# A change to a kernel

A Trainium2 kernel in Tile for eight cores. Each change is traced through the code before it is run; then its result is given, and at the end why.

## The inputs

From the reference program:

~~~python
D_MODEL = 1024
BATCH = 1
SEQ = 1024
DEPTH = 2
GRID_W = 64
CTX_LEN = 256
HEAD_DIM = 64
N_HEADS_TOTAL = D_MODEL // HEAD_DIM
A_HEADS = N_HEADS_TOTAL // 2
A_KV_HEADS = A_HEADS // 4
A_REP = A_HEADS // A_KV_HEADS
B_HEADS = N_HEADS_TOTAL // 4
C_HEADS = N_HEADS_TOTAL // 4
DIFF_DIM = HEAD_DIM // 2
WIN_H_MAX = 8
WIN_W = 16
Q_BLOCK = 128
FFN_DIM = ((8 * D_MODEL // 3 + 127) // 128) * 128
ROPE_THETA = 10000.0
EPS = 1e-6
IN_SIZES = (A_HEADS * HEAD_DIM, A_KV_HEADS * HEAD_DIM, A_KV_HEADS * HEAD_DIM,
            B_HEADS * HEAD_DIM, B_HEADS * HEAD_DIM, B_HEADS * HEAD_DIM,
            C_HEADS * HEAD_DIM, C_HEADS * HEAD_DIM, C_HEADS * HEAD_DIM)
IN_COLS = A_HEADS * HEAD_DIM + 2 * A_KV_HEADS * HEAD_DIM + 3 * B_HEADS * HEAD_DIM + 3 * C_HEADS * HEAD_DIM
kernel_name = "hybrid_gqa_natten_diffattn_convffn_prefix"
_drawn_inputs = setup_float32
def setup_float32(seed: int = 0) -> dict:
    key = jax.random.key(0)
    ks = jax.random.split(key, 26)
    D = D_MODEL
    def nrm(k, shape, s):
        return jax.random.normal(k, shape, jnp.float32) * s
    return {
        "x": nrm(ks[0], (BATCH, SEQ, D), 1.0),
        "c": nrm(ks[1], (BATCH, D), 1.0),
        "ctx": nrm(ks[2], (BATCH, CTX_LEN, D), 1.0),
        "c_ctx": nrm(ks[3], (D,), 1.0),
        "w_ada": nrm(ks[4], (DEPTH, D, 6 * D), 0.5 * D ** -0.5),
        "b_ada": nrm(ks[5], (DEPTH, 6 * D), 0.01),
        "g_norm1": 1.0 + nrm(ks[6], (DEPTH, D), 0.01),
        "w_in": nrm(ks[7], (DEPTH, D, IN_COLS), D ** -0.5),
        "gq_a": 1.0 + nrm(ks[8], (DEPTH, HEAD_DIM), 0.01),
        "gk_a": 1.0 + nrm(ks[9], (DEPTH, HEAD_DIM), 0.01),
        "gq_b": 1.0 + nrm(ks[10], (DEPTH, HEAD_DIM), 0.01),
        "gk_b": 1.0 + nrm(ks[11], (DEPTH, HEAD_DIM), 0.01),
        "rpb_b": nrm(ks[12], (DEPTH, B_HEADS, 2 * WIN_H_MAX - 1, 2 * WIN_W - 1), 0.02),
        "gq_c": 1.0 + nrm(ks[13], (DEPTH, DIFF_DIM), 0.01),
        "gk_c": 1.0 + nrm(ks[14], (DEPTH, DIFF_DIM), 0.01),
        "lambda_q1": nrm(ks[15], (DEPTH, DIFF_DIM), 0.1),
        "lambda_k1": nrm(ks[16], (DEPTH, DIFF_DIM), 0.1),
        "lambda_q2": nrm(ks[17], (DEPTH, DIFF_DIM), 0.1),
        "lambda_k2": nrm(ks[18], (DEPTH, DIFF_DIM), 0.1),
        "g_subln": 1.0 + nrm(ks[19], (DEPTH, 2 * DIFF_DIM), 0.01),
        "w_out": nrm(ks[20], (DEPTH, D, D), D ** -0.5),
        "g_norm2": 1.0 + nrm(ks[21], (DEPTH, D), 0.01),
        "w_up": nrm(ks[22], (DEPTH, D, 2 * FFN_DIM), D ** -0.5),
        "conv_w": nrm(ks[23], (DEPTH, 3, 2 * FFN_DIM), 3 ** -0.5),
        "conv_b": nrm(ks[24], (DEPTH, 2 * FFN_DIM), 0.01),
        "w_down": nrm(ks[25], (DEPTH, FFN_DIM, D), FFN_DIM ** -0.5),
    }
def setup_float32(seed=0):
    import zlib
    import numpy as np
    out = dict(_drawn_inputs(seed))
    spreads = {}
    factors = {'b_ada': 3.761,
     'g_norm1': 8.0,
     'gq_a': 8.0,
     'gk_a': 8.0,
     'gq_b': 8.0,
     'gk_b': 8.0,
     'rpb_b': 30.382,
     'gq_c': 8.0,
     'gk_c': 8.0,
     'lambda_q1': 8.0,
     'lambda_k1': 8.0,
     'lambda_q2': 8.0,
     'lambda_k2': 8.0,
     'g_subln': 42.158,
     'g_norm2': 8.0,
     'conv_b': 8.0}
    for name, (base, spread) in spreads.items():
        noise = np.random.default_rng([zlib.crc32(name.encode()), seed]).standard_normal(out[name].shape)
        drawn = base * np.exp(spread * noise) if base else spread * noise
        out[name] = __import__('jax').numpy.asarray(drawn.astype(out[name].dtype))
    for name, factor in factors.items():
        out[name] = (out[name] * factor).astype(out[name].dtype)
    return out
def setup_inputs():
    return {k: jnp.asarray(v).astype(jnp.bfloat16) for k, v in setup_float32(0).items()}
~~~

## The kernel

This version passes the check below. Parts that the changes do not touch are left out, as marked.

~~~python
import math
import numpy as np
import concourse.bass as bass
from concourse import mybir
BF = mybir.dt.bfloat16
F16 = mybir.dt.float16
F32 = mybir.dt.float32
ACTF = mybir.ActivationFunctionType
ALU = mybir.AluOpType
AX = mybir.AxisListType
ET = mybir.EngineType
GRP = [list(range(8))]
ALL = ("core_a", "core_b", "hbm")
EPS = 1e-6
P = 128
NT = 160
FFT = 22
# ... lines 18 to 43 left out
def _mask_table():
    m = np.full((8, 128, 640), -1e30, np.float32)
    for p in range(8):
        r0 = 2 * _win_start(p)
        for q in range(128):
            r, c = 2 * p + q // 64, q % 64
            rs = min(max(r - 4, 0), 8)
            cs = min(max(c - 8, 0), 48)
            for kr in range(rs, rs + 8):
                j = kr - r0
                assert 0 <= j < 10
                m[p, q, j * 64 + cs:j * 64 + cs + 16] = 0.0
# ... lines 56 to 59 left out
def kernel(tc, ins, outs):
    nc = tc.nc
    V, S, G, T = nc.vector, nc.scalar, nc.gpsimd, nc.tensor
# ... lines 63 to 81 left out
    with ExitStack() as es:
        cp = es.enter_context(tc.sbuf_pool(name="cst", bufs=1))
        ar = es.enter_context(tc.sbuf_pool(name="ar", bufs=1))
        wk = es.enter_context(tc.sbuf_pool(name="wk", bufs=1))
        pp = es.enter_context(tc.psum_pool(name="ps", bufs=1))
        dr = es.enter_context(tc.tile_pool(name="dr", bufs=1, space=bass.MemoryType.DRAM))
        def pt(name="pt"):
            return pp.tile([P, 512], F32, name=name, tag="t", bufs=6)
        def po(name="po"):
            return pp.tile([P, 512], F32, name=name, tag="o", bufs=2)
        def aft(a, b):
            tc.add_manual_dep(a.ins, b.ins.name, mybir.DependencyInfo(mybir.DependencyClass.Sync, mybir.DependencyReason.DATA), reason="load order")
        def mm(out, lhsT, rhs, start=True, stop=True):
            return T.matmul(out, lhsT=lhsT, rhs=rhs, start=start, stop=stop)
        def order(a, b):
            tc.add_manual_dep(a.ins, b.ins.name, mybir.DependencyInfo(mybir.DependencyClass.NoSync, mybir.DependencyReason.DATA), reason="table order")
# ... lines 98 to 101 left out
        rowA = cp.tile([28, 128], BF, name="rowA")
        rowB = cp.tile([44, 128], BF, name="rowB")
        cbft = cp.tile([P, 384], BF, name="cbft")
        c16t = cp.tile([P, 1280], F16, name="c16t")
        nc.sync.dma_start(out=rowA[0:8], in_=ins["c"][0, :].rearrange("(k f) -> k f", f=128))
        nc.scalar.dma_start(out=rowA[8:16], in_=ins["c_ctx"][:].rearrange("(k f) -> k f", f=128))
        nc.scalar.dma_start(out=rowA[16:28], in_=ins["b_ada"][:, :].rearrange("l (k f) -> (l k) f", f=128))
        nc.scalar.dma_start(out=cbft[:], in_=d_cbf[:, :])
        wada = [ar.tile([P, 8, 768], BF, name="wada0", offset=40960)]
        nc.sync.dma_start(out=wada[0][:], in_=ins["w_ada"][0].rearrange("(k p) n -> p k n", p=P))
        xin = ar.tile([P, 1024], BF, name="xin", offset=65536)
        nc.sync.dma_start(out=xin[:], in_=ins["x"][0])
        cin = ar.tile([32, 1024], BF, name="cin", offset=67584)
        nc.sync.dma_start(out=cin[:], in_=ins["ctx"][0])
        nc.scalar.dma_start(out=c16t[:], in_=d_c16[:, :])
        tload = S.preload_act_table_set(LNEXP)
        for nm, r, n in (("g_norm1", 0, 16), ("g_norm2", 16, 16)):
            nc.gpsimd.dma_start(out=rowB[r:r + n], in_=ins[nm][:, :].rearrange("l (k f) -> (l k) f", f=128))
        GR = {}
        r = 32
        for nm, d in (("gq_a", 64), ("gk_a", 64), ("gq_b", 64), ("gk_b", 64), ("gq_c", 32), ("gk_c", 32)):
            GR[nm] = r
# ... lines 124 to 135 stand in the diff
        win = {}
        pid = nc.sync.partition_id()
        rope = cp.tile([P, 4, NT], F32, name="rope")
        nc.sync.dma_start(out=rope[:], in_=d_rope[bass.ds(pid, 1)].rearrange("o p a t -> (o p) a t"))
        ident16 = c16t[:, 0:128]
        b64, b32 = c16t[:, 128:256], c16t[:, 256:384]
        identb, onesb, flipb = cbft[:, 0:128], cbft[:, 128:256], cbft[:, 256:384]
        def sel(i, b):
            o = 384 + i * 224 + b * 32
            return c16t[:, o:o + 96]
        ones32 = cp.tile([P, 128], F32, name="ones32")
        G.memset(ones32[:], 1.0)
        mp64 = [cp.tile([P, 4, 65], F16, name="mp64_%d" % i) for i in range(2)]
        mp96 = [cp.tile([P, 4, 97], F16, name="mp96_%d" % i) for i in range(2)]
        mpx64 = cp.tile([P, 3, 65], F16, name="mpx64")
        mpx96 = cp.tile([P, 2, 97], F16, name="mpx96")
        for t in mp64 + mp96 + [mpx64, mpx96]:
            G.memset(t[:], 0.0)
        kABm = cp.tile([P, 6, NT], F16, name="kABm")
        G.memset(kABm[64:128], 1.0)
        kCm = cp.tile([P, 8, NT], F16, name="kCm")
        G.memset(kCm[96:128], 1.0)
        vm = cp.tile([P, 10, 66], F16, name="vm")
        G.memset(vm[:], 1.0)
        vcm = cp.tile([32, 10, 66], F16, name="vcm")
        G.memset(vcm[:], 1.0)
        hal = cp.tile([P, 10, 8, 4], F16, name="hal")
        G.memset(hal[:], 0.0)
        QA = cp.tile([P, 8, NT], F16, name="QA")
        QB = cp.tile([P, 4, NT], F16, name="QB")
        QC = cp.tile([P, 8, NT], F16, name="QC")
# ... lines 167 to 171 left out
        tp = pp.tile([P, 1024], BF, name="tpv", tag="t", bufs=6)
# ... lines 173 to 175 left out
        for hf in range(2):
            tp = pp.tile([P, 4, 256], BF, name="tpx", tag="t", bufs=6)
# ... lines 178 to 185 left out
        V.tensor_scalar(se[:], se[:], 1.0, None, op0=ALU.add)
        V.reciprocal(se[:], se[:])
        V.tensor_tensor(sc0[:], vecA[:, 0:16], se[:], ALU.mult)
        mv = cp.tile([P, 8, 4], F16, name="mv")
# ... lines 190 to 193 left out
        def modulation(l):
            ps = pt("psm")
            for j in range(6):
                for k in range(8):
                    mm(ps[:, j * 4:j * 4 + 4], wada[l][:, k, j * 128:(j + 1) * 128], mv[:, k, :], k == 0, k == 7)
            pm = cp.tile([P, 6, 2], F32, name="pm%d" % l)
            psv = ps[:, 0:24].rearrange("p (j s) -> p j s", s=4)
            pa = cp.tile([P, 6, 2], F32, name="pa%d" % l)
            V.tensor_tensor(pa[:], psv[:, :, 0:2], vecA[:, 16 + 6 * l:22 + 6 * l].unsqueeze(2).to_broadcast([P, 6, 2]), ALU.add)
            V.tensor_tensor(pm[:], psv[:, :, 2:4], pa[:], ALU.add)
            return pm
        def mod_bcast(l, pm):
            mod = cp.tile([P, 8, 12], F32, name="mod%d" % l)
            with tc.collective(replica_groups=GRP, shared_outs=[mod[:]], sems=1) as cc:
                inc = cc.remote_dma_broadcast_einops(mod[:], pm[:].rearrange("p j s -> p (j s)"), remote_sem=cc.sems[0], repeat="R p f -> S p R f")
                cc.wait_inc(cc.sems[0], inc, acquire=[mod[:]])
                tr = cc.triggers[-1]
            mods.append(mod[:].rearrange("p r (j s) -> p (r j) s", s=2))
            return tr
        tr0 = mod_bcast(0, modulation(0))
        load_win(0, win, ("akv", "bkv", "ckv", "qa", "bq", "cq"), tr0)
        gq = {}
        gsc = cp.tile([P, 12], F32, name="gsc")
        tp = pp.tile([P, 1024], BF, name="tpw", tag="t", bufs=6)
        T.transpose(tp[:, 0:44], rowB[:], identb[0:44, 0:44])
        V.tensor_copy(vec[:], tp[:, 0:44])
        for j, (nm, sc) in enumerate((("gq_a", 0.125), ("gk_a", 1.0), ("gq_b", 0.125), ("gk_b", 1.0), ("gq_c", 32 ** -0.5), ("gk_c", 1.0))):
            V.tensor_scalar(gsc[:, 2 * j:2 * j + 2], vec[:, GR[nm]:GR[nm] + 2], sc, None, op0=ALU.mult)
            for l in range(2):
                gq[nm, l] = gsc[:, 2 * j + l:2 * j + l + 1]
        lrow = cp.tile([1, 384], BF, name="lrow")
        for j, nm in enumerate(("lambda_q1", "lambda_k1", "lambda_q2", "lambda_k2")):
            nc.gpsimd.dma_start(out=lrow[0:1, 0:256].rearrange("o (l j d) -> o l j d", l=2, d=32)[:, :, j, :], in_=ins[nm][:, :].unsqueeze(0))
        nc.gpsimd.dma_start(out=lrow[0:1, 256:384], in_=ins["g_subln"][:, :].rearrange("l d -> (l d)").unsqueeze(0))
# ... lines 228 to 239 left out
        R = dr.tile([4232], BF, name="R")
# ... lines 241 to 247 left out
        def load_raw(l):
            bt = wk.tile([P, 4, 10, 64], BF, name="braw%d" % l, tag="braw")
            for i in range(2):
                off = (r0s - pid) * 62 + (256 + l * 1860 + (7 - i) * 31 + 15 - 63)
# ... lines 252 to 267 left out
        ps = pt("psl")
# ... lines 269 to 286 left out
        def new_bias(l):
            biases.append(wk.tile([P, 4, 640], BF, name="bias%d" % l, tag="bias"))
        def build_bias(l, h):
            rawv = braw[l][:, h].rearrange("p j c -> p (j c)")
            dst = biases[l][:, h, :]
            for a, b in ((0, 512), (512, 640)):
                ps = pt("psb")
# ... lines 294 to 299 left out
        class Norm:
# ... lines 301 to 306 left out
            def scales(self):
                l, c0 = self.l, self.c0
# ... lines 309 to 311 left out
            def square(self, m0, n=1):
                S.activation(self.sq[:, m0:m0 + n, :self.W], xT[:, m0:m0 + n, :self.W], ACTF.Square)
            def summed(self, m):
                mm(self.ps[:, :self.W], onesb, self.sq[:, m, :self.W], m == 0, m == 7)
            def rstd(self):
                W = self.W
# ... lines 318 to 328 left out
            def apply(self, out, ox, oc, lo=None):
                W = self.W
# ... lines 331 to 362 left out
        nrm = None
        for l in range(2):
            last = l == 1
            W = 128 if last else NT
# ... lines 367 to 370 left out
            if nrm is None:
                nrm = Norm(0, 1, NT)
# ... lines 373 to 390 left out
            class Heads:
# ... lines 392 to 396 left out
                def proj(self, tiles, uselo=False):
                    Wn = self.Wn
                    for part in range(2 if uselo else 1):
                        hx = (h16, hlo)[part]
                        for j, (w, cs) in tiles:
                            for k in range(8):
                                mm(self.pv[:, j, :Wn], w[:, k, cs:cs + 128], hx[:, k, :Wn], self.first, j == self.n - 1 and k == 7 and part == uselo)
                                self.first = False
                def square(self):
                    n, Wn = self.n, self.Wn
                    self.sq = wk.tile([P, 3, NT], F16, name="sqh", tag="sqh", bufs=2)
                    S.activation(self.sq[:, 0:n, :Wn], self.pv[:, 0:n, :Wn], ACTF.Square, scale=1.0 / 16)
                def stat(self):
                    n, Wn = self.n, self.Wn
                    self.sv = pt("ss")[:, 0:480].rearrange("p (n t) -> p n t", t=NT)
                    mm(self.sv[:, 0:n, :Wn], self.blk, self.sq[:, 0:n, :Wn])
                    rs = self.rs = wk.tile([P, 3, NT], F32, name="rsh", tag="rsh", bufs=2)
                    S.activation(rs[:, 0:n, :Wn], self.sv[:, 0:n, :Wn], ACTF.Ln, bias=epst[:])
                    S.activation(rs[:, 0:n, :Wn], rs[:, 0:n, :Wn], ACTF.Exp, scale=-0.5)
                def rope(self, j0, n, g, which):
                    Wn = self.Wn
                    qn = wk.tile([P, 3, NT], F32, name="qn", tag="qn", bufs=2)
                    V.scalar_tensor_tensor(out=qn[:, 0:n, :Wn], in0=self.pv[:, j0:j0 + n, :Wn], scalar=g, in1=self.rs[:, j0:j0 + n, :Wn], op0=ALU.mult, op1=ALU.mult)
                    shf = wk.tile([P, 3, NT], F32, name="shf", tag="shf", bufs=2)
                    V.stream_shuffle(out=shf[:, 0:n, :Wn], in_=qn[:, 0:n, :Wn], mask=[i ^ 1 for i in range(32)])
                    t2 = wk.tile([P, 3, NT], F32, name="t2", tag="t2", bufs=2)
                    G.tensor_tensor(t2[:, 0:n, :Wn], shf[:, 0:n, :Wn], rope[:, which + 1, :Wn].unsqueeze(1).to_broadcast([P, n, Wn]), ALU.mult)
                    V.tensor_tensor(qn[:, 0:n, :Wn], qn[:, 0:n, :Wn], rope[:, which, :Wn].unsqueeze(1).to_broadcast([P, n, Wn]), ALU.mult)
                    return qn, t2
                def do_A(self, j0, n, g, dest, head0, between=None):
                    Wn = self.Wn
                    qn, t2 = self.rope(j0, n, g, 0)
                    if between is not None:
                        between()
                    for par in range(2):
                        sl = slice(64 * par, 64 * par + 64)
                        V.tensor_tensor(dest[0:64, head0 + par:head0 + 2 * n:2, :Wn], qn[sl, 0:n, :Wn], t2[sl, 0:n, :Wn], ALU.add)
                def do_B(self, j0, n, g, dest, head0):
                    Wn = self.Wn
                    for par in range(2):
                        sl = slice(64 * par, 64 * par + 64)
                        V.scalar_tensor_tensor(out=dest[0:64, head0 + par:head0 + 2 * n:2, :Wn], in0=self.pv[sl, j0:j0 + n, :Wn], scalar=g[sl], in1=self.rs[sl, j0:j0 + n, :Wn], op0=ALU.mult, op1=ALU.mult)
                def do_C1(self, g):
                    Wn = self.Wn
                    qn, t2 = self.rope(0, 2, g, 2)
                    V.tensor_tensor(qn[:, 0:2, :Wn], qn[:, 0:2, :Wn], t2[:, 0:2, :Wn], ALU.add)
                    hi = self.hi = wk.tile([P, 2, NT], F16, name="chi", tag="chi", bufs=2)
                    S.copy(hi[:, :, :Wn], qn[:, 0:2, :Wn])
                    lw = self.lw = wk.tile([P, 2, NT], F16, name="clo", tag="clo", bufs=2)
                    V.tensor_tensor(lw[:, :, :Wn], qn[:, 0:2, :Wn], hi[:, :, :Wn], ALU.subtract)
                def do_C2(self, dest, hb, lb):
                    Wn = self.Wn
                    for m0, n in ((0, 3), (3, 3), (6, 2)):
                        ps = pt("psc")
                        for m in range(m0, m0 + n):
                            c0 = (m - m0) * NT
                            mm(ps[0:96, c0:c0 + Wn], sel(m % 4, hb), self.hi[:, m // 4, :Wn], True, False)
                            mm(ps[0:96, c0:c0 + Wn], sel(m % 4, lb), self.lw[:, m // 4, :Wn], False, True)
                        src = ps[0:96, 0:480].rearrange("p (n t) -> p n t", t=NT)[:, 0:n, :Wn]
# ... lines 456 to 459 left out
            def vproj(vt, a, b, np_, part):
                ps = pt("pv")
                if part == 0:
                    for (w, cs, c0, n) in ((win["akv"], 128, 0, 128), (win["bkv"], 256, 128, 256)):
                        for k in range(8):
                            mm(ps[0:np_, c0:c0 + n], h16[:, k, a:b], w[:, k, cs:cs + n], k == 0, k == 7)
                    S.copy(vt[0:np_, 0:6, 0:64], ps[0:np_, 0:384].rearrange("p (n d) -> p n d", d=64))
                else:
                    for k in range(8):
                        mm(ps[0:np_, 0:256], h16[:, k, a:b], win["ckv"][:, k, 256:512], k == 0, k == 7)
                    S.copy(vt[0:np_, 6:10, 0:64], ps[0:np_, 0:256].rearrange("p (n d) -> p n d", d=64))
            wi = win
            gath = tc.collective(replica_groups=GRP, shared_outs=[kABf, kCf, vr[:], vcr[:]], sems=4)
            gc = gath.__enter__()
            gw, gtr = [], []
            def send(o, m):
                i = len(gw)
                gw.append((i, gc.remote_dma_broadcast_einops(o, m, remote_sem=gc.sems[i], repeat="R p f -> S p R f"), o))
                gtr.append(gc.triggers[-1])
            ka = Heads(3, NT, b64)
            ka.proj(((0, (wi["akv"], 0)), (1, (wi["bkv"], 0)), (2, (wi["bkv"], 128))))
            ka.square()
# ... lines 482 to 484 left out
            ka.do_A(0, 1, gq["gk_a", l], kABm, 0, lambda: ka.do_B(1, 2, gq["gk_b", l], kABm, 2))
            send(kABf, kABm[:].rearrange("p h t -> p (h t)"))
            send(vr[:], vm[:].rearrange("p n d -> p (n d)"))
            kc = Heads(2, NT, b32)
            kc.proj(((0, (wi["ckv"], 0)), (1, (wi["ckv"], 128))), lo)
            kc.square()
            vproj(vcm, 128, 160, 32, 0)
            kc.stat()
            vproj(vcm, 128, 160, 32, 1)
            send(vcr[:], vcm[:].rearrange("p n d -> p (n d)"))
# ... lines 495 to 506 stand in the diff
            kc.do_C2(kCm, 3, 4)
            send(kCf, kCm[:].rearrange("p h t -> p (h t)"))
            for i, inc, o in gw:
                gc.wait_inc(gc.sems[i], inc, acquire=[o])
            gath.__exit__(None, None, None)
            trig = gtr[-1]
            q1 = Heads(3, W, b64)
            q1.proj(((0, (wi["qa"], 384)), (1, (wi["bq"], 0))))
            q0.stat()
            q1.proj(((2, (wi["bq"], 128)),))
            q1.square()
# ... lines 518 to 520 left out
            for q4 in range(4):
                nc.sync.dma_start(out=vct[32 * q4:32 * q4 + 32], in_=vcr[:, q4:8:4, :])
            for s in range(2):
                src = ins["w_out"][l].rearrange("(a s h f) n -> s f a h n", a=2, s=2, h=4)[s]
                for a in (0, 1):
                    d = nc.sync.dma_start(out=wo[64 * s:64 * s + 64, 4 * a:4 * a + 4, :], in_=src[:, a])
                    aft(d, trig)
            load_wu(0)
            if l == 0:
                wada.append(ar.tile([P, 8, 768], BF, name="wada1", offset=28672))
                nc.sync.dma_start(out=wada[1][:], in_=ins["w_ada"][1].rearrange("(k p) n -> p k n", p=P))
# ... lines 532 to 537 stand in the diff
            O16 = wk.tile([P, 8 * NT], F16, name="O16", tag="sq8")[:, 0:1024].rearrange("p (k s d) -> p k s d", k=8, s=2)
            oc = wk.tile([P, 4, 64], F32, name="oc", tag="oc")
            xA = kABx[:].rearrange("p h r t -> p h (r t)")
            xC = kCx[:].rearrange("p h r t -> p h (r t)")
            def subln(ocv, dst):
                sq = wk.tile([P, 4, 64], F32, name="sqo", tag="sqo")
                n = ocv.shape[1]
                G.tensor_tensor(sq[:, 0:n], ocv, ocv, ALU.mult)
                rr = wk.tile([P, 4], F32, name="rr", tag="rr")
                V.tensor_reduce(out=rr[:, 0:n], in_=sq[:, 0:n], axis=AX.X, op=ALU.add)
                S.activation(rr[:, 0:n], rr[:, 0:n], ACTF.Ln, scale=1.0 / 64, bias=epst[:])
                S.activation(rr[:, 0:n], rr[:, 0:n], ACTF.Exp, scale=-0.5)
                G.tensor_tensor(sq[:, 0:n], ocv, rr[:, 0:n].unsqueeze(2).to_broadcast([P, n, 64]), ALU.mult)
                G.tensor_tensor(dst, sq[:, 0:n], gsubs[l][:].unsqueeze(1).to_broadcast([P, n, 64]), ALU.mult)
            class Quad:
                def __init__(self, ty, g, idx):
                    self.ty, self.g = ty, g
                    self.D = 96 if ty == "C" else 64
                    self.R = P
# ... lines 557 to 581 left out
                def M(self, u):
                    D, ty, Kr = self.D, self.ty, self.Kr
                    if u == 0:
                        self.nm = wk.tile([P, 4, 3], F32, name="nm", tag="nm", bufs=3)
                    nm = self.nm
                    qx = self.Q[:, self.q0 + u, 0:128]
                    if ty == "B":
                        sx = pt("sx")
                        mm(sx[:], identb, bias[:, u, 0:512], True, False)
                        mm(sx[:], qx, Kr[:, bass.ds(rv, 4), 2 + u, 0:128], False, True)
                        V.tensor_reduce(out=nm[:, u, 0:1], in_=sx[:], axis=AX.X, op=ALU.max, negate=True)
                        sx = pt("sx")
                        mm(sx[:, 0:128], identb, bias[:, u, 512:640], True, False)
                        mm(sx[:, 0:128], qx, Kr[:, bass.ds(rv + 4, 1), 2 + u, 0:128], False, True)
                        mm(sx[:, 128:384], qx, xA[:, 2 + u, :])
                        V.tensor_reduce(out=nm[:, u, 1:2], in_=sx[:, 0:384], axis=AX.X, op=ALU.max, negate=True)
                    else:
                        ki = self.kidx(u)
                        for hf in range(2):
                            sx = pt("sx")
                            mm(sx[:], qx, Kr[:, 4 * hf:4 * hf + 4, ki, 0:128])
                            V.tensor_reduce(out=nm[:, u, hf:hf + 1], in_=sx[:], axis=AX.X, op=ALU.max, negate=True)
                        if u % 2 == 1:
                            sc_ = pt("sc")
                            for v in (u - 1, u):
                                mm(sc_[:, (v % 2) * 256:(v % 2) * 256 + 256], self.Q[:, self.q0 + v, 0:128], self.Kx[:, self.kidx(v), :])
                            V.tensor_reduce(out=nm[:, u - 1:u + 1, 2], in_=sc_[:].rearrange("p (a b) -> p a b", a=2), axis=AX.X, op=ALU.max, negate=True)
                    if u == 3:
                        n = 2 if ty == "B" else 3
                        V.tensor_reduce(out=self.mp[:, :, D], in_=nm[:, :, 0:n], axis=AX.X, op=ALU.min)
                def Mfin(self):
                    D = self.D
                    mr = pt("mr")
                    for u in range(4):
                        mm(mr[0:D + 1, u * 128:(u + 1) * 128], self.mp[:, u, :], ident16)
                    S.copy(self.Q[D:D + 1, self.q0:self.q0 + 4, 0:128], mr[D:D + 1, :].rearrange("p (u t) -> p u t", u=4))
                def E(self, kt):
                    D, Q, q0, ty = self.D, self.Q, self.q0, self.ty
                    st = pt("st")
                    if ty == "A":
                        mm(st[:], self.kt_ap(0, kt), Q[:, q0:q0 + 4, 0:128])
                    else:
                        for u in range(4):
                            w = ty == "B" and kt < self.nkx
                            mm(st[:, u * 128:(u + 1) * 128], self.kt_ap(u, kt), Q[:, q0 + u, 0:128], True, not w)
                            if w:
                                mm(st[:, u * 128:(u + 1) * 128], bias[:, u, kt * 128:(kt + 1) * 128], identb, False, True)
                    pe = wk.tile([P, 512], F16, name="pe", tag="pe", bufs=12)
# ... lines 630 to 651 left out
            class CtxQuad:
# ... lines 653 to 658 left out
                def M(self, i):
# ... lines 660 to 666 left out
                    elif i == 1:
                        sA = pt("sA")
                        for g in range(2):
                            mm(sA[:, g * 256:(g + 1) * 256], self.qax[0:64, g, :], xA[0:64, g, :])
                        V.tensor_reduce(out=nx[:, 0:2], in_=sA[:].rearrange("p (a b) -> p a b", a=2), axis=AX.X, op=ALU.max, negate=True)
                    else:
                        sC = pt("sC")
                        for h in range(4):
                            for m in range(2):
                                mm(sC[32 * h:32 * h + 32, m * 256:(m + 1) * 256], QC[0:96, 2 * h + m, 128:160], xC[0:96, 2 * h + m, :])
# ... lines 677 to 679 left out
                def Mfin(self):
                    mr = pt("mrc")
                    for j in range(3):
                        mm(mr[0:65, j * 128:(j + 1) * 128], mpx64[:, j, :], ident16)
                    S.copy(QA[64:65, :, 128:160], mr[64:65, 0:256].rearrange("p (u t) -> p u t", t=32))
                    S.copy(QB[64:65, :, 128:160], mr[64:65, 256:384].rearrange("p (u t) -> p u t", t=32))
                    mr = pt("mrd")
                    for j in range(2):
                        mm(mr[0:97, j * 128:(j + 1) * 128], mpx96[:, j, :], ident16)
                    for j in range(2):
                        S.copy(QC[96:97, j:8:2, 128:160], mr[96:97, j * 128:(j + 1) * 128].rearrange("p (u t) -> p u t", t=32))
                def E(self, set_):
                    st = pt("stc")
                    for c in range(2):
                        rk = slice(128 * c, 128 * c + 128)
                        if set_ < 2:
                            mm(st[:, c * 128:(c + 1) * 128], xA[:, set_, rk], QA[:, 4 * set_:4 * set_ + 4, 128:160])
                        else:
                            for h in range(4):
                                o_ = st[:, c * 128 + 32 * h:c * 128 + 32 * h + 32]
                                if set_ == 2:
                                    mm(o_, xA[:, 2 + h, rk], QB[:, h, 128:160])
                                else:
                                    m = 2 * h + set_ - 3
                                    mm(o_, xC[:, m, rk], QC[:, m, 128:160])
                    S.activation(self.pc[:, set_].rearrange("p c t -> p (c t)"), st[:, 0:256], ACTF.Exp)
                def PV(self, set_):
                    if set_ == 0:
                        self.o = po("ocx")
                    o, pc = self.o, self.pc
                    for h in range(1 if set_ < 2 else 4):
                        for c in range(2):
                            if set_ < 2:
                                mm(o[:, set_ * 66:set_ * 66 + 65], pc[:, set_, c, :], vct[:, c, set_ * 66:set_ * 66 + 65], c == 0, c == 1)
                            else:
                                blk = (2 + h) if set_ == 2 else (6 + h)
                                mm(o[32 * h:32 * h + 32, set_ * 66:set_ * 66 + 65], pc[:, set_, c, 32 * h:32 * h + 32], vct[:, c, blk * 66:blk * 66 + 65], c == 0, c == 1)
                def N(self):
# ... lines 718 to 720 left out
                    V.tensor_scalar(rc[:, 4:5], rc[:, 4:5], lams[l][:], None, op0=ALU.mult)
                    V.tensor_tensor(self.O16c[:, 0:3, :], ov[:, 0:3, 0:64], rc[:, 0:3].unsqueeze(2).to_broadcast([P, 3, 64]), ALU.mult)
                    ot = wk.tile([P, 4, 64], F32, name="otc", tag="ot", bufs=2)
                    V.tensor_tensor(ot[:, 0:2], ov[:, 3:5, 0:64], rc[:, 3:5].unsqueeze(2).to_broadcast([P, 2, 64]), ALU.mult)
                    occ = wk.tile([P, 1, 64], F32, name="occ", tag="occ")
                    G.tensor_tensor(occ[:], ot[:, 0:1], ot[:, 1:2], ALU.subtract)
                    subln(occ[:], self.O16c[:, 3:4, :])
            OT = wk.tile([P, 8, NT], F16, name="OT", tag="hlo")
            def out_half(hf):
                tp = pp.tile([P, 4, 128], F16, name="tpo", tag="t", bufs=6)
# ... lines 731 to 733 left out
            def out_ctx(O16c):
                tp = pp.tile([P, 2, 128], F16, name="tpoc", tag="t", bufs=6)
# ... lines 736 to 739 left out
            if not last:
                cq_ = CtxQuad()
                quads.append(cq_)
            quads.append(Quad("C", 1, 1))
            events = {}
            def at(pos, f, *a):
                events.setdefault(pos, []).append((f, a))
            def x_copy(d, s_):
                G.tensor_copy(d[:].rearrange("p h r t -> p r h t"), s_[:, :, :, 128:160])
            hcol = [None]
            def halo_entry():
                o = [halv]
                if l == 0:
                    o.append(mod1[:])
                hcol[0] = tc.collective(replica_groups=GRP, shared_outs=o, sems=2)
                hcol.append(hcol[0].__enter__())
            if l == 0:
                mod1 = cp.tile([P, 8, 12], F32, name="mod1")
                pm1 = []
                mods.append(mod1[:].rearrange("p r (j s) -> p (r j) s", s=2))
            def mod1_send():
# ... lines 761 to 768 stand in the diff
            at(-10, qc.square)
            at(-8, q1.do_A, 0, 1, gq["gq_a", l], QA, 6, lambda: q1.do_B(1, 2, gq["gq_b", l], QB, 0))
            at(-6, qc.stat)
            for h in range(4):
                at(-5 + 2 * h, build_bias, l, h)
            at(2, qc.do_C1, gq["gq_c", l])
            at(4, x_copy, kCx, kCr)
            at(7, qc.do_C2, QC, 2, 0)
            if l == 0:
                at(12, late_setup)
# ... lines 779 to 784 stand in the diff
                for u in range(q.nM):
                    at(start - 13 + 2 * u, q.M, u)
                at(start - 3, q.Mfin)
                for kt in range(q.nk):
                    at(start + kt, q.E, kt)
                    at(start + kt + LAG, q.PV, kt)
                at(start + q.nk - 1 + LAG, q.N)
                if q is quads[-1]:
                    at(start + 5, out_half, 0)
                if not last and q is quads[-1]:
                    at(start + 9, out_ctx, cq_.O16c)
                start += q.nk
            for pos in sorted(events):
                for f, a in events[pos]:
                    f(*a)
            if not last:
# ... lines 801 to 811 stand in the diff
                V.scalar_tensor_tensor(out=xT[:, m, 0:128], in0=ps[:, 0:128], scalar=mod[:, 8 * chunk + m, 0:1], in1=xT[:, m, 0:128], op0=ALU.mult, op1=ALU.add)
                if not last:
                    V.scalar_tensor_tensor(out=xT[:, m, 128:160], in0=ps[:, cx:cx + 32], scalar=mod[:, 8 * chunk + m, 1:2], in1=xT[:, m, 128:160], op0=ALU.mult, op1=ALU.add)
            big = [pt("pwo") for _ in range(4)]
            psm = [big[m // 2][:, (m % 2) * 160:(m % 2) * 160 + 160] for m in range(8)]
            for m in range(8):
                for k in range(4):
                    mm(psm[m][:, :W], wo[:, k, m * 128:(m + 1) * 128], OT[:, k, :W], k == 0 and m % 2 == 0, False)
            out_half(1)
            nrm = Norm(l, 2, W)
            nrm.scales()
            for m in range(8):
                for k in range(4, 8):
                    mm(psm[m][:, :W], wo[:, k, m * 128:(m + 1) * 128], OT[:, k, :W], False, k == 7 and m % 2 == 1)
                if m % 2 == 1:
                    for mm_ in (m - 1, m):
                        resid(psm[mm_], mm_, 2, 128)
                        nrm.square(mm_)
                    if m >= 3:
                        nrm.summed(m - 3)
                        nrm.summed(m - 2)
            nrm.summed(6)
            nrm.summed(7)
            nrm.rstd()
            hm = wk.tile([P, 8, 4], F16, name="hm", tag="hm")
            if last:
                V.memset(hm[:], 0.0)
            nrm.edges(hm)
            cc = hcol[1]
            inc = cc.remote_dma_broadcast_einops(halv, hm[:].rearrange("p k c -> p (k c)"), remote_sem=cc.sems[0], repeat="R p f -> S p R f")
            cc.wait_inc(cc.sems[0], inc, acquire=[halv])
            hcol[0].__exit__(None, None, None)
            h2 = wk.tile([P, 8, 164], F16, name="h2", tag="h16")
            nrm.apply(h2, 1, 131)
            tsilu = S.preload_act_table(ACTF.Silu)
            pv_ = nc.vector.partition_id()
            hl = hal[:, bass.ds(pv_, 1)].rearrange("p o k c -> p (o k) c")
            hr = hal[:, bass.ds(pv_ + 2, 1)].rearrange("p o k c -> p (o k) c")
            V.tensor_copy(h2[:, :, 0:1], hl[:, :, 1:2])
            V.tensor_copy(h2[:, :, 129:130], hr[:, :, 0:1])
# ... lines 852 to 866 stand in the diff
                    i = 2 * ci + j
                    ps = pt("pu")
                    for u in range(2):
                        for k in range(8):
                            mm(ps[:, u * 164:u * 164 + W2], wu[:, k, u * 256 + j * 128:u * 256 + j * 128 + 128], h2[:, k, :W2], k == 0, k == 7)
                    ys = []
                    for u in range(2):
                        m = u * FFT + i
                        y = wk.tile([P, 256], F32, name="y%d" % u, tag="pe", bufs=12)
                        S.activation(y[:, :Wc], ps[:, u * 164 + 1:u * 164 + 1 + Wc], ACTF.Identity, scale=cw(l, 1, m), bias=cb(l, m))
                        ys.append(y)
                    for tap in (0, 2):
                        for u in range(2):
                            V.scalar_tensor_tensor(out=ys[u][:, :Wc], in0=ps[:, u * 164 + tap:u * 164 + tap + Wc], scalar=cw(l, tap, u * FFT + i), in1=ys[u][:, :Wc], op0=ALU.mult, op1=ALU.add)
                    if pend is not None:
                        finish_up(pend)
                    pend = (i, ys)
                if last and ci in (1, 2, 3, 4):
# ... lines 885 to 892 stand in the diff
                        tp = pt("tpx2")
                        for m in range(4):
                            T.transpose(tp[:, m * 128:(m + 1) * 128], xT[:, 4 * hf + m, 0:128], id32[:])
                        S.copy(xtok[:, hf * 512:hf * 512 + 512], tp[:])
                    else:
                        tp = pt("tpg")
# ... lines 899 to 945 stand in the diff
            region.__exit__(None, None, None)
~~~

## The check

Each version is built for the chip and then run in the instruction-level simulator with its race detector on. The run must end, and the outputs must be finite and agree with the reference within bounds. A version can fail by a data race, a semaphore race, a deadlock, NaN or inf, wrong values, a read of memory that it has not written, or a refusal by the build. The simulator fills memory that was never written with NaN and refuses most reads of bytes that still belong to an earlier tile. Tile gives a tile its slot at its first write; tiles of one tag take their slots in the order in which the code first writes them, while other ready work may be reordered; a deadlock over slots is found when the kernel is built. The race detector takes semaphore waits and drains, with what follows from them, as order. Queue order serves between TensorE's matmuls and transposes, except in the row-tile case below; on another engine it does not order a compute instruction's write after an earlier compute instruction's read, whatever the distance. It also counts as data races, when nothing orders them, two engines on one PSUM bank and 32-partition quadrant, reads included; two matmuls from different row tiles of one tiling mode into one bank and quadrant; and two Pool instructions in which different Q7 cores both read or both write the same 16 partitions, the cores being counted from each operand's start partition. A wait on an engine's compute instruction covers its earlier compute instructions. Most reads of SBUF or PSUM bytes last written under another tensor's name are refused, padding included.

## Change 1, to the kernel above

~~~diff
--- before.py
+++ after.py
@@ -124,12 +124,13 @@
             n = 128 // d
             nc.gpsimd.dma_start(out=rowB[r:r + 2].rearrange("p (j d) -> p j d", d=d), in_=ins[nm][:, :].unsqueeze(1).to_broadcast([2, n, d]))
             r += 2
-        WIN = {"ckv": (1792, 512, 0), "akv": (512, 256, 8192), "cq": (1536, 256, 12288), "bkv": (1024, 512, 16384),
-               "qa": (0, 512, 24576), "bq": (768, 256, 32768)}
+        WCOL = {"ckv": (1792, 512), "akv": (512, 256), "cq": (1536, 256), "bkv": (1024, 512), "qa": (0, 512), "bq": (768, 256)}
+        WOFF = [{"ckv": 0, "akv": 8192, "cq": 12288, "bkv": 16384, "qa": 24576, "bq": 32768},
+                {"akv": 16384, "bkv": 20480, "ckv": 28672, "cq": 36864, "qa": 0, "bq": 8192}]
         def load_win(l, w, names, after=None):
             for nm in names:
-                c0, n, off = WIN[nm]
-                w[nm] = ar.tile([P, 8, n], BF, name="win_%s%d" % (nm, l), offset=off)
+                c0, n = WCOL[nm]
+                w[nm] = ar.tile([P, 8, n], BF, name="win_%s%d" % (nm, l), offset=WOFF[l][nm])
                 d = nc.sync.dma_start(out=w[nm][:], in_=ins["w_in"][l, :, c0:c0 + n].rearrange("(k p) n -> p k n", p=P))
                 if after is not None:
                     aft(d, after)
@@ -495,12 +496,18 @@
             kc.do_C1(gq["gk_c", l])
             wo = ar.tile([P, 8, 1024], BF, name="wo%d" % l, offset=0)
             wus = {}
-            WUOFF = [16384, 24576, 32768, 93184]
+            WUOFF = [16384, 24576, 32768, 90112, 40960, 76800, 0, 8192, 90112, 40960, 76800]
+            WDOFF = [49152, 56320, 60416, 64512, 68608, 72704, 84992, 100608, 49152, 56320, 60416]
+            wds = {}
             def load_wu(ci):
-                t = ar.tile([P, 8, 512], BF, name="wu%d_%d" % (l, ci), offset=WUOFF[ci % 4])
+                t = ar.tile([P, 8, 512], BF, name="wu%d_%d" % (l, ci), offset=WUOFF[ci])
                 for u in range(2):
                     nc.sync.dma_start(out=t[:, :, u * 256:(u + 1) * 256], in_=ins["w_up"][l, :, u * 2816 + ci * 256:u * 2816 + ci * 256 + 256].rearrange("(k p) n -> p k n", p=P))
                 wus[ci] = t
+            def load_wd(ci):
+                t = ar.tile([P, 2, 1024], BF, name="wd%d_%d" % (l, ci), offset=WDOFF[ci])
+                nc.sync.dma_start(out=t[:], in_=ins["w_down"][l, ci * 256:ci * 256 + 256, :].rearrange("(k p) n -> p k n", p=P))
+                wds[ci] = t
             q0 = Heads(3, W, b64)
             q0.proj(((0, (wi["qa"], 0)), (1, (wi["qa"], 128)), (2, (wi["qa"], 256))))
             q0.square()
@@ -532,6 +539,7 @@
             else:
                 load_wu(1)
                 load_wu(2)
+                load_wu(3)
             halv = hal[:, 1:9].rearrange("p r k c -> p r (k c)")
             new_bias(l)
             bias = biases[l]
@@ -761,8 +769,8 @@
                 cc = hcol[1]
                 inc = cc.remote_dma_broadcast_einops(mod1[:], pm1[0][:].rearrange("p j s -> p (j s)"), remote_sem=cc.sems[1], repeat="R p f -> S p R f")
                 cc.wait_inc(cc.sems[1], inc, acquire=[mod1[:]])
-                load_wu(1)
-                load_wu(2)
+                for ci in (1, 2, 3):
+                    load_wu(ci)
             at(-14, x_copy, kABx, kABr)
             at(-12, qc.proj, ((0, (wi["cq"], 0)),), lo)
             at(-10, qc.proj, ((1, (wi["cq"], 128)),), lo)
@@ -779,6 +787,10 @@
                 at(14, lambda: pm1.append(modulation(1)))
                 at(18, mod1_send)
             at(12, halo_entry)
+            def mid_loads():
+                load_wu(4)
+                load_wd(0)
+            at(30, mid_loads)
             start = 0
             LAG = 3
             for qi, q in enumerate(quads):
@@ -801,11 +813,11 @@
                 G.memset(QA[64:65], 0.0)
                 G.memset(QB[64:65], 0.0)
                 G.memset(QC[96:97], 0.0)
-            load_wu(3)
-            wd = ar.tile([P, FFT, 1024], BF, name="wd%d" % l, offset=40960)
-            def load_wd(k0, n, after=None):
-                d = nc.sync.dma_start(out=wd[:, k0:k0 + n, :], in_=ins["w_down"][l, k0 * 128:(k0 + n) * 128, :].rearrange("(k p) n -> p k n", p=P))
-            load_wd(0, 7)
+            load_wd(1)
+            load_wd(2)
+            load_wu(5)
+            for ci in range(3, 8):
+                load_wd(ci)
             W2 = 130 if last else 164
             mod = mods[l]
             def resid(ps, m, chunk, cx):
@@ -852,15 +864,34 @@
             if not last:
                 V.tensor_copy(h2[:, :, 130:131], hl[:, :, 3:4])
                 V.tensor_copy(h2[:, :, 163:164], hr[:, :, 2:3])
-            hid = ar.tile([P, FFT, 162], F16, name="hid%d" % l, offset=86016)
+            load_wu(6)
+            load_wu(7)
             Wc = W2 - 2
+            hid = []
+            for ci in range(11):
+                if ci < 8:
+                    t = wk.tile([P, 960], F16, name="hid%d" % ci, tag=("qn", "shf", "t2", "rsh")[ci // 2], bufs=2)
+                else:
+                    t = ar.tile([P, 324], F16, name="hid%d_%d" % (ci, l), offset=53248 + 672 * (ci - 8))
+                hid.append(t[:, 0:324].rearrange("p (j t) -> p j t", j=2))
             def finish_up(pend):
                 i, ys = pend
                 silu = S.activation(ys[1][:, :Wc], ys[1][:, :Wc], ACTF.Silu)
-                G.tensor_tensor(hid[:, i, :Wc], ys[0][:, :Wc], ys[1][:, :Wc], ALU.mult)
+                G.tensor_tensor(hid[i // 2][:, i % 2, :Wc], ys[0][:, :Wc], ys[1][:, :Wc], ALU.mult)
             pend = None
             if not last:
                 win = {}
+                dn = [pt("dn"), pt("dn"), po("dn")]
+                def down(ci, ms=range(8), stop=False):
+                    for m in ms:
+                        o_ = dn[m // 3][:, (m % 3) * 162:(m % 3) * 162 + Wc]
+                        for j in range(2):
+                            mm(o_, wds[ci][:, j, m * 128:(m + 1) * 128], hid[ci][:, j, :Wc], ci == 0 and j == 0 and m % 3 == 0, stop and j == 1 and m in (2, 5, 7))
+            else:
+                dn = [pt("dn"), pt("dn")]
+                def down(ci, c0, c1, start=False, stop=False):
+                    for j in range(2):
+                        mm(dn[c0 // 512][:, c0 % 512:c0 % 512 + c1 - c0], hid[ci][:, j, 0:128], wds[ci][:, j, c0:c1], start and j == 0, stop and j == 1)
             for ci in range(11):
                 wu = wus[ci]
                 for j in range(2):
@@ -885,8 +916,8 @@
                     hf = ci % 2
                     if ci < 3:
                         if ci == 1:
-                            xtok = ar.tile([P, 1024], F32, name="xtok", offset=0)
-                            gtok = ar.tile([P, 1024], F32, name="gtok", offset=4096)
+                            xtok = ar.tile([P, 1024], F32, name="xtok", offset=16384)
+                            gtok = ar.tile([P, 1024], F32, name="gtok", offset=20480)
                             dg = wk.tile([P, 8, 128], F32, name="dg", tag="tn")
                             for m in range(8):
                                 G.tensor_scalar(dg[:, m, :], id32[:], mod[:, 40 + m, 0:1], None, op0=ALU.mult)
@@ -899,47 +930,61 @@
                         for m in range(4):
                             mm(tp[:, m * 128:(m + 1) * 128], ones32[:], dg[:, 4 * hf + m, :])
                         S.copy(gtok[:, hf * 512:hf * 512 + 512], tp[:])
-                if ci + 4 < 11:
-                    load_wu(ci + 4)
-                if ci in (0, 2, 4):
-                    load_wd(7 + 5 * (ci // 2), 5)
+                if 3 <= ci <= 8:
+                    if last:
+                        down(ci - 3, 0, 512, ci == 3)
+                    else:
+                        down(ci - 3)
+                if ci in (3, 4, 5):
+                    load_wu(ci + 5)
+                    load_wd(ci + 5)
                 if not last:
-                    if ci == 8:
-                        load_win(1, win, ("ckv", "akv"))
-                    if ci == 9:
-                        load_win(1, win, ("bkv",))
+                    load_win(1, win, {2: ("akv", "bkv"), 4: ("ckv",), 5: ("cq",), 6: ("qa",), 7: ("bq",)}.get(ci, ()))
             finish_up(pend)
             if not last:
-                load_win(1, win, ("cq", "qa", "bq"))
                 load_raw(1)
                 tload = S.preload_act_table_set(LNEXP)
                 nrm = Norm(1, 1, NT)
                 nrm.scales()
-            if not last:
+                down(6)
+                down(7)
                 for m in range(8):
-                    ps = pt("pd")
-                    for k in range(FFT):
-                        mm(ps[:, :Wc], wd[:, k, m * 128:(m + 1) * 128], hid[:, k, :Wc], k == 0, k == FFT - 1)
-                    resid(ps, m, 5, 130)
+                    for ci in (8, 9, 10):
+                        down(ci, (m,), ci == 10)
+                    resid(dn[m // 3][:, (m % 3) * 162:(m % 3) * 162 + 162], m, 5, 130)
                     nrm.square(m)
                     if m >= 1:
                         nrm.summed(m - 1)
             else:
-                every = [ar.tile([P, 8, 256], BF, name="every%d" % c, offset=8192 + 4096 * c) for c in range(4)]
-                with tc.collective(replica_groups=GRP, shared_outs=[e[:] for e in every], sems=4) as cc:
-                    for c in range(4):
-                        cs = slice(c * 256, c * 256 + 256)
-                        ps = pt("pd")
-                        for k in range(FFT):
-                            mm(ps[:, 0:256], hid[:, k, 0:128], wd[:, k, cs], k == 0, k == FFT - 1)
+                PC = ((0, 256), (256, 512), (512, 768), (768, 896), (896, 1024))
+                every = [ar.tile([P, 8, b - a], BF, name="every%d" % a, offset=24576 + 16 * a) for a, b in PC]
+                with tc.collective(replica_groups=GRP, shared_outs=[e[:] for e in every], sems=5) as cc:
+                    def emit(c):
+                        a, b = PC[c]
+                        cs, n = slice(a, b), b - a
                         of = wk.tile([P, 256], F32, name="of", tag="pe", bufs=12)
-                        om = wk.tile([P, 256], BF, name="om", tag="om", bufs=4)
-                        V.tensor_tensor(of[:], ps[:, 0:256], gtok[:, cs], ALU.mult)
-                        V.tensor_tensor(om[:], of[:], xtok[:, cs], ALU.add)
-                        inc = cc.remote_dma_broadcast_einops(every[c][:], om[:], remote_sem=cc.sems[c], repeat="R p f -> S p R f")
+                        om = wk.tile([P, 256], BF, name="om", tag="om", bufs=5)
+                        V.tensor_tensor(of[:, :n], dn[a // 512][:, a % 512:a % 512 + n], gtok[:, cs], ALU.mult)
+                        V.tensor_tensor(om[:, :n], of[:, :n], xtok[:, cs], ALU.add)
+                        inc = cc.remote_dma_broadcast_einops(every[c][:], om[:, :n], remote_sem=cc.sems[c], repeat="R p f -> S p R f")
                         cc.wait_inc(cc.sems[c], inc, acquire=[every[c][:]])
-                for c in range(4):
-                    nc.sync.dma_start(out=outs[0][0].rearrange("(r p) n -> p r n", p=P)[:, :, c * 256:c * 256 + 256], in_=every[c][:])
+                    for ci in (6, 7, 8):
+                        down(ci, 0, 512)
+                    for ci in range(9):
+                        down(ci, 512, 768, ci == 0)
+                    for ci in (9, 10):
+                        down(ci, 0, 512, stop=ci == 10)
+                    emit(0)
+                    emit(1)
+                    for ci in (9, 10):
+                        down(ci, 512, 768)
+                    emit(2)
+                    for c in (3, 4):
+                        for ci in range(11):
+                            down(ci, PC[c][0], PC[c][1], stop=c == 4 and ci == 10)
+                        emit(c)
+                for c, (a, b) in enumerate(PC):
+                    nc.sync.dma_start(out=outs[0][0].rearrange("(r p) n -> p r n", p=P)[:, :, a:b], in_=every[c][:])
             if not last:
                 nrm.summed(7)
                 nrm.rstd()
~~~

### Trace

1. Hunks in order.
- `WIN` splits into `WCOL` and per-layer `WOFF`; layer 1's input weights move.
- `WUOFF`, `WDOFF`: eleven offsets each; `wd` becomes tiles of 4096 bytes.
- `load_wu(3)` moves before attention (layer 1) and into `mod1_send` (layer 0).
- `mid_loads` at position 30: wu4 and wd0.
- After attention: wd1, wd2, wu5, wd3 to wd7; later wu6, wu7.
- `hid` becomes 11 tiles: eight in wk tags qn/shf/t2/rsh, three in ar.
- `dn`: layer 0 takes two "t" banks and one "o"; layer 1 takes two "t". `down` accumulates from ci 3.
- `xtok`, `gtok`, `every` move; five output pieces, `sems=5`, `om` bufs 5.

2. Layer 0 input weights. `WOFF[0]` repeats the old offsets, and `WCOL` repeats the columns and widths. Nothing changes there.

3. Arena during the layer 0 FFN. wu tiles hold 8192 bytes: wu0 16384..24576, wu1 24576..32768, wu2 32768..40960, wu3 90112..98304, wu4 40960..49152, wu5 76800..84992, wu6 0..8192, wu7 8192..16384. wd0 is 49152..53248, wd1 to wd5 run 56320..76800, wd6 is 84992..89088, wd7 is 100608..104704. The three ar `hid` tiles are 648 bytes each at 53248, 53920 and 54592, ending at 55240. No two first-round tiles overlap.

4. Does a reload overwrite a tile that is still needed? At ci 3, `load_wu(8)` takes wu3's bytes after wu3's matmuls, and `load_wd(8)` takes wd0's after `down(0)`. At ci 4, wu9 replaces wu4 and wd9 replaces wd1, after `down(1)`. At ci 5, wu10 replaces wu5 and wd10 replaces wd2, after `down(2)`. The line `if 3 <= ci <= 8` stands before `if ci in (3, 4, 5)`, so every reader is already traced.

5. Layer 1 weights loaded in layer 0. At ci 2, akv 16384..20480 and bkv 20480..28672 cover wu0 and wu1, both used. At ci 4, ckv 28672..36864 covers ends of wu1 and wu2; at ci 5, cq 36864..40960 covers wu2; at ci 6, qa covers wu6, whose matmuls just preceded; at ci 7, bq covers part of wu7. All six names are loaded once, and `win = {}` is set before the loop.

6. Can layer 1's own loads meet their readers the wrong way? `wo` 0..16384 covers qa and bq, both read by q0 and q1 earlier. wu0 covers akv and part of bkv, read earlier. wu1 covers ckv, read by `kc.proj` and vproj. But wu2, 32768..40960, covers cq, and `at(-12, qc.proj, ...)` and `at(-10, ...)` are traced after `load_wu(2)`. Is that a deadlock? The cq bytes are already loaded, and the qc matmuls need h16, cq and a PSUM bank, none of which comes from wu2 or the loads behind it. The wu2 DMA merely waits for cq's release; PE is a different queue. No cycle closes. In layer 0 `wo` against cq at 12288..16384 has the same shape, and the same argument holds there.

7. `mid_loads` at 30 and `load_wu(3)` run inside attention. wu4 and wd0 take 40960..53248, where an attention buffer may lie; those declarations are left out, as is the list `quads`. The printed code gives a wait on the release of whatever occupies the bytes. Do its readers depend on these loads? The attention matmuls read K, Q and V tiles, filled before the events begin; none reads wu or wd before the FFN. The same answer serves wu3 at 90112. The peers' next-layer writes to shared outs sit behind the collective's own ready signal.

8. `hid` in wk. `[P, 960]` F16 is 1920 bytes, equal to `[P, 3, NT]` F32, so the tags do not grow. Tiles 0,1 take qn's two slots, 2,3 shf, 4,5 t2, 6,7 rsh. Heads use these tags only before the FFN and again in layer 1, after every `down`. Writes and reads cover the same `[j, :Wc]`; in layer 1 Wc is 128, the width read.

9. Is each `hid` finished when `down(ci-3)` reads it? After ci 3, `pend` holds i = 7, so i up to 6 is finished; `down(0)` needs 0 and 1. At ci 8, `down(5)` needs 10 and 11, and 16 is finished. The tail runs after `finish_up(pend)`.

10. Layer 0 PSUM. Each output is 162 fp32 wide, at 0, 162 and 324, ending at 486 of 512. The start flag falls on m = 0, 3, 6 with ci 0, j 0; it clears the bank's bits, and m = 1, 2, 4, 5, 7 then overwrite on their first write. The Trainium skill's PSUM page allows exactly this: the first flag only on the first matmul issued in the bank, with disjoint columns. Every m gets ci 0 to 5 in the loop, 6 and 7, then 8, 9, 10: eleven chunks, once each.

11. `resid` reads m = 0 before m = 1's last matmuls write the same bank. Is there a collision? Both go through one `dn` tile, and same-bank pairs of two engines within a tensor are serialized. Reading before the bank's last stop flag is also met: the PSUM page says a synchronised read within a group is allowed and that `last_mm` has no effect.

12. Slots: `dn` holds two of six "t" and one of two "o"; four "t" banks serve `pu`, and `nrm` can use the other "o" if it takes one (its allocation is left out). `dn` is first written at ci 3, after the previous norm's `rstd`. Each `pu` frees after its conv reads, so four banks suffice.

13. Layer 1 PSUM. dn[0] columns 0..512 start at ci 3 with chunk 0, receive 0 to 5 in the loop, 6 to 8, then 9 and 10. dn[1] starts with chunk 0 on 512..768, clearing the bank; 0 to 8, emit 0 and 1, then 9, 10 and emit 2. Columns 768..896 and 896..1024 then accumulate without a start on cleared bits: the first write overwrites, the rest add. The earlier 512..768 is untouched. M is 128, N at most 512; operands are F16 and BF16 in SBUF.

14. Output. `every` offsets are 24576 + 16a with 16(b-a) bytes each: 24576, 28672, 32768, 36864, 38912, ending at 40960. That covers wu1 and wu2, used by then. xtok and gtok at 16384 and 20480 are created at ci 1, after wu0's last matmul. Five semaphores match five pieces; `om` has five buffers, and a 128-wide piece writes and sends only `:n`.

15. Space: the printed top of ar goes from 101376 to 104704 and `om` adds 512 bytes. The full total cannot be formed; the growth is small.

16. Weighing. No printed line leads to a fault. The riskiest new accesses are wu2 over layer 1's cq, closed by `qc.proj` needing nothing from that load, and the mid-bank read in `resid(dn[m // 3]...)`, closed by the single start per bank and same-tile serialization. Residual risk lies in unseen arena declarations and total space. The forecast is that the version passes.

Verdict before the run: it passes the check (chance of passing: 77 in 100).

### Result

The version deadlocked.

~~~text
concourse.bass_interp.DeadlockException: Deadlock detected!
Tile wd1_8_4280 (needed by I-4281, InstDMACopy from kernel.py::509) is waiting for a slot of tag 'offset=49152 bytes=4096 bufs=1 align_bytes=32' of pool 'ar' (bufs=1); all of that tag's slots are held by wd1_0_3618.
If the tiles on a line above must be live at the same time, raise bufs= for their tag or give some of them another tag.
If tiles on the same bytes must be live at the same time, give one of them other bytes, for example with offset= or a larger ring window.
Core 0, ins I-4345, InstDMACopy from kernel.py::505 deadlocked waiting for instruction I-4281, InstDMACopy from kernel.py::509 to start in instruction I-4345
Core 0, ins I-4346, InstDMACopy from kernel.py::505 deadlocked waiting for instruction I-4345, InstDMACopy from kernel.py::505 to start in instruction I-4346
Core 0, ins I-4348, InstDMACopy from kernel.py::509 deadlocked waiting for instruction I-4346, InstDMACopy from kernel.py::505 to start in instruction I-4348
Core 0, ins I-4406, InstDMACopy from kernel.py::505 deadlocked waiting for instruction I-4348, InstDMACopy from kernel.py::509 to start in instruction I-4406
Core 0, ins I-4407, InstDMACopy from kernel.py::505 deadlocked waiting for instruction I-4406, InstDMACopy from kernel.py::505 to start in instruction I-4407
Core 0, ins I-4409, InstDMACopy from kernel.py::509 deadlocked waiting for instruction I-4407, InstDMACopy from kernel.py::505 to start in instruction I-4409
Core 0, ins I-4579, InstMatmult from kernel.py::95 deadlocked waiting for instruction I-4345, InstDMACopy from kernel.py::505 to complete in instruction I-4579
Core 0, ins I-4580, InstMatmult from kernel.py::95 deadlocked waiting for instruction I-4345, InstDMACopy from kernel.py::505 to complete in instruction I-4580
Core 0, ins I-4580, InstMatmult from kernel.py::95 deadlocked waiting for instruction I-4579, InstMatmult from kernel.py::95 to start in instruction I-4580
[cut]
~~~

## Trying a fix

The message says that wd1_8 waits for bytes 49152 still held by wd1_0. In layer 1 `down(ci - 3, 0, 512, ci == 3)` reads only columns 0..512 of chunk 0; `down(ci, 512, 768, ci == 0)` and the loop over `c in (3, 4)` read the rest after the loop. Load I-4281 thus precedes its holder's last readers. The wu9 loads I-4345 and I-4346 queue behind it, matmul I-4579 waits for I-4345, and those readers stand behind that matmul on TensorE. The new `WDOFF` repeats 49152, 56320 and 60416, so wd1_9 and wd1_10 have the same slip; the message is cut. Layer 1 needs bytes whose readers are past: wu1 and wu2 end at ci 2. `every` then moves onto wu6 and wu7. This keeps the order of output pieces.

~~~diff
--- before.py
+++ after.py
@@ -498,5 +498,5 @@
             wus = {}
             WUOFF = [16384, 24576, 32768, 90112, 40960, 76800, 0, 8192, 90112, 40960, 76800]
-            WDOFF = [49152, 56320, 60416, 64512, 68608, 72704, 84992, 100608, 49152, 56320, 60416]
+            WDOFF = [49152, 56320, 60416, 64512, 68608, 72704, 84992, 100608] + ([24576, 28672, 32768] if last else [49152, 56320, 60416])
             wds = {}
             def load_wu(ci):
@@ -958,5 +958,5 @@
             else:
                 PC = ((0, 256), (256, 512), (512, 768), (768, 896), (896, 1024))
-                every = [ar.tile([P, 8, b - a], BF, name="every%d" % a, offset=24576 + 16 * a) for a, b in PC]
+                every = [ar.tile([P, 8, b - a], BF, name="every%d" % a, offset=16 * a) for a, b in PC]
                 with tc.collective(replica_groups=GRP, shared_outs=[e[:] for e in every], sems=5) as cc:
                     def emit(c):
~~~

In layer 1 wd8 to wd10 take 24576..36864, free after ci 2 and clear of gtok, which ends at 24576. `every` takes 0..16384, clear of xtok, after wu6 and wu7 are read at ci 6 and 7. Layer 0 keeps its offsets, and no space is added. The remaining risk is a second fault that the deadlock hid, such as the reads of `dn` within an open group. A pass is likely. Chance of passing: 84 in 100.

The patched version stopped with an error in the simulator.

~~~text
concourse.bass_interp.WorkerFailure: Worker process crashed during simulation: 1 (exit code 1), 2 (exit code 1), 4 (exit code 1), 5 (exit code 1), 6 (exit code 1), 7 (exit code 1), 8 (exit code 1)
Worker 1 raised RuntimeError: Attempt to read from psum tensor dn_1895 but that data is in the middle of an accumulation group.
(The other workers' errors are in this exception's `raised`, and on stderr.)
~~~

### A second try, on top of the first

The deadlock over 49152 is gone, and a fault that it hid shows: a read of dn_1895 inside an accumulation group. The number is below wd1_0_3618, so this is likely layer 0's `dn`. There the stop falls only on m = 2, 5, 7 at ci 10, yet `resid` reads m = 0 when that bank has had no stop. The passing `psm` reads an even m only after its bank's odd m carries the stop. So each bank must close first: `resid`, `square` and `summed` move behind m = 2, 5, 7. Layer 1 has the same slip: `emit(2)` and `emit(3)` read dn[1], whose only stop is in piece 4. A bank for each of the pieces at 512, 768 and 896, with its own start and stop, keeps the early sends.

~~~diff
--- before.py
+++ after.py
@@ -889,8 +889,9 @@
                             mm(o_, wds[ci][:, j, m * 128:(m + 1) * 128], hid[ci][:, j, :Wc], ci == 0 and j == 0 and m % 3 == 0, stop and j == 1 and m in (2, 5, 7))
             else:
-                dn = [pt("dn"), pt("dn")]
+                dn = {a: pt("dn") for a in (0, 512, 768, 896)}
+                dn[256] = dn[0]
                 def down(ci, c0, c1, start=False, stop=False):
                     for j in range(2):
-                        mm(dn[c0 // 512][:, c0 % 512:c0 % 512 + c1 - c0], hid[ci][:, j, 0:128], wds[ci][:, j, c0:c1], start and j == 0, stop and j == 1)
+                        mm(dn[c0][:, c0 % 512:c0 % 512 + c1 - c0], hid[ci][:, j, 0:128], wds[ci][:, j, c0:c1], start and j == 0, stop and j == 1)
             for ci in range(11):
                 wu = wus[ci]
@@ -952,8 +953,10 @@
                     for ci in (8, 9, 10):
                         down(ci, (m,), ci == 10)
-                    resid(dn[m // 3][:, (m % 3) * 162:(m % 3) * 162 + 162], m, 5, 130)
-                    nrm.square(m)
-                    if m >= 1:
-                        nrm.summed(m - 1)
+                    if m in (2, 5, 7):
+                        for r_ in range(m - m % 3, m + 1):
+                            resid(dn[r_ // 3][:, (r_ % 3) * 162:(r_ % 3) * 162 + 162], r_, 5, 130)
+                            nrm.square(r_)
+                            if r_ >= 1:
+                                nrm.summed(r_ - 1)
             else:
                 PC = ((0, 256), (256, 512), (512, 768), (768, 896), (896, 1024))
@@ -965,5 +968,5 @@
                         of = wk.tile([P, 256], F32, name="of", tag="pe", bufs=12)
                         om = wk.tile([P, 256], BF, name="om", tag="om", bufs=5)
-                        V.tensor_tensor(of[:, :n], dn[a // 512][:, a % 512:a % 512 + n], gtok[:, cs], ALU.mult)
+                        V.tensor_tensor(of[:, :n], dn[a][:, a % 512:a % 512 + n], gtok[:, cs], ALU.mult)
                         V.tensor_tensor(om[:, :n], of[:, :n], xtok[:, cs], ALU.add)
                         inc = cc.remote_dma_broadcast_einops(every[c][:], om[:, :n], remote_sem=cc.sems[c], repeat="R p f -> S p R f")
@@ -978,9 +981,9 @@
                     emit(1)
                     for ci in (9, 10):
-                        down(ci, 512, 768)
+                        down(ci, 512, 768, stop=ci == 10)
                     emit(2)
                     for c in (3, 4):
                         for ci in range(11):
-                            down(ci, PC[c][0], PC[c][1], stop=c == 4 and ci == 10)
+                            down(ci, PC[c][0], PC[c][1], ci == 0, ci == 10)
                         emit(c)
                 for c, (a, b) in enumerate(PC):
~~~

Every read of `dn` now follows its bank's stop, and each group has one start. In layer 1 `dn` takes four of the six "t" banks, three of them first written after the last `pu`, so two stay free. Layer 0 takes no more banks and still sums m in order. No SBUF space is added. A further hidden fault, in left-out buffers or in the values, is the remaining risk; a pass is likely. Chance of passing: 83 in 100.

The patched version passed the check.

The run confirms both repairs together, on the simulator and not on a chip. The patch cures the deadlock: each late load now takes bytes whose readers are past. For the group reads it meets a rule of the check; the layer 1 banks were not tested apart from the layer 0 order. In layer 0 `resid` of m = 0 now waits for the matmuls of m = 1 and 2 as well.

## Why change 1 failed

A slot is free only after its holder's last reader. Before the change `wd` was one tile holding all `FFT` blocks, so within a layer no `w_down` chunk took another's bytes. The tail of layer 1 cannot run ahead: its first write to `dn[1]`, a tile of tag "t", must follow the first writes of the `pu` tiles. It also closes a second cycle, since `down(8, 512, 768, ...)` precedes `down(0, 768, 896)` on the same bank. Layer 0 may keep the sharing, because its `down(ci - 3)` covers all eight `m`.

The second fault has its own rule: the simulator refuses a read of data that is in the middle of an accumulation group, one that has had no stop flag. The Trainium skill's PSUM page allows a synchronised read within a group on the hardware, where `last_mm` has no effect; the check is stricter.

On a chip. The build stops while the instructions are being ordered, so no program exists and nothing reaches a chip.

The trace in hindsight. Step 4 went wrong: "wd9 replaces wd1, after `down(1)`" and "so every reader is already traced". It took `down` as using up a whole chunk, which holds for layer 0, where `ms=range(8)`, but not for the half-width call of layer 1.

Step 13 then listed chunks 0 to 8 on 512..768 and all eleven on 768..1024, hence later reads of chunks 0, 1 and 2, but never took them back to step 4. Searching the `else` branch for every use of `wds[0]` would have shown three calls that read it after `load_wd(8)`, and the sync queue order the cycle.

Step 11 asked about the read before the bank's last stop and answered it with what the hardware allows. The check also has to accept the read, and it does not. The passing `psm` code, which puts the stop before the first `resid` of a bank, was the printed pattern to compare with. The patched version follows it. Step 13 also lists emit 2 before the matmuls on 768..1024, without asking where the stop of `dn[1]` stands.

Step 16's "No printed line leads to a fault" is false: it rests on step 4 and on step 11, whose facts about the hardware hold but do not answer for the check.

Steps 6 and 7 asked the right question about loads that wait for a release, but not for `load_wd(8)`. Step 6 also says "wu1 covers ckv", where layer 1's wu1 (24576..32768) covers the last half of bkv and the first half of ckv. Step 7 says that the K, Q and V tiles are "filled before the events begin", which is false: `x_copy` at -14 and 4, `q1.do_A` at -8 and `qc.do_C2` at 7 are events that fill some of them. None of these reads wu or wd, so no fault follows from it.

To carry over. When a change reuses a weight tile's bytes for a later chunk, list every reader of the earlier chunk in each branch, partial-column passes in the tail included, and check that none has to run after work that needs the new load or a load queued behind it. When several outputs share one PSUM bank and one accumulation group, also check that the group's stop comes before the first read of the bank: the hardware may allow an earlier read where the check refuses it.
